# A change to a kernel

A Trainium2 kernel in raw Bass. Each change is traced through the code before it is run; then its result is given, and at the end why.

## The inputs

From the reference program:

~~~python
D_MODEL = 1024
BATCH = 1
SEQ = 1024
DEPTH = 2
MEM_LEN = 256
A_HEADS = 8
A_HEAD_DIM = 64
IDX_HEADS = 4
IDX_DIM = 64
TOPK_MAX = 256
B_HEADS = 4
B_QK_DIM = 64
B_V_DIM = 2 * B_QK_DIM
MIX_WIDTH = A_HEADS * A_HEAD_DIM + B_HEADS * B_V_DIM
MEM_HEADS = 4
MEM_HEAD_DIM = D_MODEL // MEM_HEADS
D_FF = 2816
CONV_WIDTH = 3
ROPE_THETA = 500000.0
ROPE_FRACTION = 4
Q_BLOCK = 128
EPS = 1e-6
SPLITS = (A_HEADS * A_HEAD_DIM, A_HEAD_DIM, A_HEAD_DIM,
          IDX_HEADS * IDX_DIM, IDX_DIM, IDX_HEADS,
          2 * B_HEADS * B_QK_DIM, 2 * B_HEADS * B_QK_DIM, B_HEADS * B_V_DIM)
IN_WIDTH = sum(SPLITS)
kernel_name = 'hybrid_dsa_diffattn_convglu_trunk'
_drawn_inputs = setup_inputs
def setup_inputs(seed: int = 0) -> dict:
    key = jax.random.key(seed)
    ks = jax.random.split(key, 24)
    f32 = jnp.float32
    def nrm(k, shape, scale):
        return jax.random.normal(k, shape, f32) * scale
    def gain(k, shape):
        return 1.0 + 0.02 * jax.random.normal(k, shape, f32)
    offset = jax.random.randint(ks[2], (BATCH, 1), 0, 1024, dtype=jnp.int32)
    positions = offset + jnp.arange(SEQ, dtype=jnp.int32)[None, :]
    return {
        'x': nrm(ks[0], (BATCH, SEQ, D_MODEL), 1.0),
        'mem': nrm(ks[1], (BATCH, MEM_LEN, D_MODEL), 1.0),
        'positions': positions,
        'mix_norm_g': gain(ks[3], (DEPTH, D_MODEL)),
        'w_in': nrm(ks[4], (DEPTH, D_MODEL, IN_WIDTH), D_MODEL ** -0.5),
        'lambda_q1': nrm(ks[5], (DEPTH, B_QK_DIM), 0.1),
        'lambda_k1': nrm(ks[6], (DEPTH, B_QK_DIM), 0.1),
        'lambda_q2': nrm(ks[7], (DEPTH, B_QK_DIM), 0.1),
        'lambda_k2': nrm(ks[8], (DEPTH, B_QK_DIM), 0.1),
        'diff_norm_g': gain(ks[9], (DEPTH, B_V_DIM)),
        'w_out': nrm(ks[10], (DEPTH, MIX_WIDTH, D_MODEL), MIX_WIDTH ** -0.5),
        'mem_attn_norm_g': gain(ks[11], (DEPTH, D_MODEL)),
        'mem_norm_g': gain(ks[12], (DEPTH, D_MODEL)),
        'w_q_mem': nrm(ks[13], (DEPTH, D_MODEL, D_MODEL), D_MODEL ** -0.5),
        'w_kv_mem': nrm(ks[14], (DEPTH, D_MODEL, 2 * D_MODEL), D_MODEL ** -0.5),
        'w_o_mem': nrm(ks[15], (DEPTH, D_MODEL, D_MODEL), D_MODEL ** -0.5),
        'ffn_norm_g': gain(ks[16], (DEPTH, D_MODEL)),
        'w_gate_up': nrm(ks[17], (DEPTH, D_MODEL, 2 * D_FF), D_MODEL ** -0.5),
        'conv_w': nrm(ks[18], (DEPTH, CONV_WIDTH, D_FF), CONV_WIDTH ** -0.5),
        'conv_b': nrm(ks[19], (DEPTH, D_FF), 0.02),
        'w_down': nrm(ks[20], (DEPTH, D_FF, D_MODEL), D_FF ** -0.5),
        'final_norm_g': gain(ks[21], (D_MODEL,)),
    }
def setup_inputs(seed=0):
    import zlib
    import numpy as np
    out = dict(_drawn_inputs(seed))
    spreads = {}
    factors = {'diff_norm_g': 3.555,
     'mem_attn_norm_g': 8.0,
     'mem_norm_g': 8.0,
     'ffn_norm_g': 3.036,
     'conv_b': 4.238,
     'final_norm_g': 2.742}
    for name, (base, spread) in spreads.items():
        noise = np.random.default_rng([zlib.crc32(name.encode()), seed]).standard_normal(out[name].shape)
        drawn = base * np.exp(spread * noise) if base else spread * noise
        out[name] = __import__('jax').numpy.asarray(drawn.astype(out[name].dtype))
    for name, factor in factors.items():
        out[name] = (out[name] * factor).astype(out[name].dtype)
    return out
~~~

## The kernel

This version passes the check below. Parts that the changes do not touch are left out, as marked.

~~~python
from contextlib import ExitStack
import math
import numpy as np
import concourse.bass as bass
from concourse import mybir
DEPTH, T, D, MEM, F = 2, 1024, 1024, 256, 2816
P = 128
KC = D // P
NB = T // P
HALF = 512
A_HEADS, DH, I_HEADS, B_HEADS = 8, 64, 4, 4
TOPK = 256
# ... lines 13 to 31 left out
G_CB, G_CW, G_LAM = 33, 33 + NF, 33 + 4 * NF
# ... lines 33 to 176 left out
TAB_STEPS = 12
REFUSED = 16384.0
NORMS = 3
def program(nc, x, mem, pos, cols, gfin, w_in, w_out, w_q, w_kv, w_o, w_gu, w_dn, ident_in, vecs_in, cmask_in, h_spill, qk_spill, v_spill, cs_spill, act_spill, xm_spill, kv_spill, out):
# ... lines 181 to 183 left out
    with ctx:
# ... lines 185 to 189 left out
        AB_W = 18496
# ... lines 191 to 242 left out
        cs_raw = ab("cs_raw", [P, 2, T], start=AB_W - 2 * T)
# ... lines 244 to 278 left out
        ang = ab("ang", [P, T], start=0)
        turns_i = ab("turns_i", [P, T], i32)
        turns = ab("turns", [P, T])
# ... lines 282 to 284 left out
        lam_vec = ab("lam_vec", [P, DEPTH, 4 * DH])
        lam_j = ab("lam_j", [P, 2, DH])
        coff = [CONST]
        def cst(name, shape, dt=f32):
            t = at(name, shape, dt, coff[0])
            coff[0] += (int(np.prod(shape[1:])) * (1 if dt == u8 else 4) + 31) // 32 * 32
            return t
        ident_r, cmask_r = cst("ident_r", [P, P], f32r), cst("cmask_r", [P, P], f32r)
        ident, cmask = ident_r[:, :].bitcast(f32), cmask_r[:, :].bitcast(f32)
        ones = cst("ones", [P, P])
        vecs = cst("vecs", [P, 1])
        gf = cst("gf", [P, KC])
        packs = cst("packs", [P, DEPTH, G_LAM])
        eps = cst("eps", [P, 1])
        lam_s, lam_e, lam = cst("lam_s", [P, 2 * DEPTH]), cst("lam_e", [P, 2 * DEPTH]), cst("lam", [P, DEPTH])
        g_diff = cst("g_diff", [P, DEPTH])
        rcol_l, rcol = cst("rcol_l", [P, NB]), cst("rcol", [P, NB])
        junk = [cst(f"junk{k}", [P, (BY_VEC[-1 - k] + 1) * P], u8) for k in range(2)]
        kept = at("kept", [P, HALF], f32, coff[0])
        above = cst("above", [P, sum(qb + 1 for qb in BY_ACT) * P], u8)
        nsel = len(SEL)
        thr_i = cst("thr_i", [P, nsel], i32)
        nv = len(BY_VEC)
        search_at = TAB + 512
        (probe, base_p, over, need, below, keys_n, refused, fewest) = (
            at(n, [P, nsel], f32, search_at + 32 * k) for k, n in enumerate(("probe", "base_p", "over", "need", "below", "keys_n", "refused", "fewest")))
        (top, below_zero, low_scale, low_bias, low) = (
            at(n, [P, nsel], f32, search_at + 320 + 32 * k) for k, n in enumerate(("top", "below_zero", "low_scale", "low_bias", "low")))
        top_i, low_i, key, flip = (at(n, [P, nsel], i32, search_at + 480 + 32 * k) for k, n in enumerate(("top_i", "low_i", "key", "flip")))
        cnt, ties_ok = cst("cnt", [P, nsel]), cst("ties_ok", [P, nsel])
        nbb, smb = (cst(n, [P, 2, 2]) for n in ("nbb", "smb"))
        rcb = at("rcb", [P, B_HEADS * NB, 2], f32, TAB)
        ratio = cst("ratio", [P, 2])
        ssb, rsb = (at(n, [P, B_HEADS * NB], f32, TAB + 256 + 128 * k) for k, n in enumerate(("ssb", "rsb")))
        mxa, nba, sma, rca = (cst(n, [P, 2, 4]) for n in ("mxa", "nba", "sma", "rca"))
        qs, nqs = cst("qs", [P, NB]), cst("nqs", [P, NB])
# ... lines 321 to 327 stand in the diff
        ps = [ctx.enter_context(nc.psum_tensor(f"ps{s}", [P, T], f32)) for s in range(SETS)]
        sems = {}
        def sem(name):
            sems[name] = ctx.enter_context(nc.semaphore(name))
            return sems[name]
        const_dma, ident_dma, pos_dma, const_done, tab_step, out_dma = (
            sem(n) for n in ("const_dma", "ident_dma", "pos_dma", "const_done", "tab_step", "out_dma"))
        x_dma = [sem(f"x_dma{tb}") for tb in range(NB)]
        full = [sem(f"full{s}") for s in range(SETS)]
        drained = [sem(f"drained{s}") for s in range(SETS)]
        w_dma = [sem(f"w_dma{s}") for s in range(2)]
        (hi_done, lo_done, sq_done, acc_done, y_done, xhi_done, xlo_done, pack_dma, spill_dma, mem_dma,
         dve_step, src_done, idx_done, exb_done, xm_done, kvhi_done, kvlo_done, qmhi_done, pthi_done, rcolm_ready, sum_pool, xm_out, ab_ready, rca_ready,
         rstd_ready, exa_done, pa_pool, pa_dve, root_done, lam_step, ms_done, memn_done, out_read, nbm_ready, pm_ready,
         gate_c, conv_done, silu_done, ahi_done, alo_done, rsm_done, sum_done, phi_done, plo_done, product_done, first_kept, second_read, c12_read, c21_read, gate_done, ga_done, xraw_done, xsum_done, up_read, qhi_done, qlo_done, vb_read, v_out, idx_dma, idx_rest, qa_dma, probe_done, count_done, low_done, thr_done, halves_go,
         cs_out, cs_in, rcol_step, rcol_ready, xs_read, scaled) = (sem(n) for n in (
             "hi_done", "lo_done", "sq_done", "acc_done", "y_done", "xhi_done", "xlo_done", "pack_dma", "spill_dma",
             "mem_dma", "dve_step", "src_done", "idx_done",
             "exb_done", "xm_done", "kvhi_done", "kvlo_done", "qmhi_done", "pthi_done", "rcolm_ready", "sum_pool", "xm_out", "ab_ready", "rca_ready", "rstd_ready", "exa_done", "pa_pool", "pa_dve", "root_done", "lam_step", "ms_done",
             "memn_done", "out_read", "nbm_ready", "pm_ready", "gate_c", "conv_done", "silu_done",
             "ahi_done", "alo_done", "rsm_done", "sum_done", "phi_done", "plo_done", "product_done", "first_kept", "second_read", "c12_read", "c21_read", "gate_done", "ga_done", "xraw_done", "xsum_done", "up_read", "qhi_done", "qlo_done", "vb_read", "v_out", "idx_dma", "idx_rest",
             "qa_dma", "probe_done", "count_done", "low_done", "thr_done", "halves_go", "cs_out", "cs_in", "rcol_step", "rcol_ready", "xs_read", "scaled"))
        stack_dma = [sem(f"stack_dma{k}") for k in range(2)]
        v_dma = [sem(f"v_dma{k}") for k in range(2)]
        qa_last = sem("qa_last")
        xm_dma = sem("xm_dma")
        fr_dma = [sem(f"fr_dma{k}") for k in range(2)]
        kv_out = [sem(f"kv_out{k}") for k in range(2)]
        kv_in = [sem(f"kv_in{k}") for k in range(2)]
        hi_out = [sem(f"hi_out{k}") for k in range(2)]
        lo_out = [sem(f"lo_out{k}") for k in range(2)]
        back_dma = [sem(f"back_dma{k}") for k in range(2)]
        gu_dma = [sem(f"gu_dma{k}") for k in range(2)]
        act_out = [sem(f"act_out{k}") for k in range(2)]
        act_in = [sem(f"act_in{k}") for k in range(KC)]
        NR = len(TILES)
        per_layer = {
# ... lines 365 to 374 left out
            xhi_done: 5 * KC + NBL, xlo_done: 4 * KC + NBL, xs_read: KC - 1,
            stack_dma[0]: 16 * 36, stack_dma[1]: 16 * 36, back_dma[0]: 16 * 4, back_dma[1]: 16 * 4}
        per_layer.update({act_in[k]: 16 * len(range(k, NF, KC)) for k in range(KC)})
        X_MIX, X_OUT, X_QM, X_FF = 0, KC, 2 * KC, 3 * KC
        now = {"layer": 0}
        def after(eng, s, n):
            v = now["layer"] * per_layer[s] + n
            if v > 0:
                eng.wait_ge(s, v)
# ... lines 384 to 391 left out
        def wait_unit(eng, g):
            l, n = divmod(g, U)
            kind, i, _, _ = UNITS[n]
            if kind == "vb" and i[1] == 0:
                eng.wait_ge(vb_read, per_layer[vb_read] * l + i[0] + 1)
# ... lines 397 to 487 left out
        def _(sp):
# ... lines 489 to 510 left out
            def load_index():
                after(sp, spill_dma, 16 * KC)
                after(sp, xlo_done, KC)
# ... lines 514 to 681 left out
                    wait_drained(sp, ("VB", 1, 1))
                    sp.dma_start(v_spill[2:4, :, :].rearrange("h p t -> p h t"), vt[:, :, :]).then_inc(v_out, 16)
            now["layer"] = DEPTH - 1
            for tb in range(NB):
                wait_drained(sp, ("Y", tb))
                sp.dma_start(out[0, tb * P:(tb + 1) * P, :], tok_out[:, tb, :]).then_inc(out_dma, 16)
            sp.wait_ge(out_dma, 16 * NB)
        @block.gpsimd
        def _(pool):
            def split_lo(g):
                if g >= DEPTH * U:
                    return
                s, c = g % 2, UNITS[g % U][3]
                if g % U in (DOWN, DOWN + 1):
                    wait_product(pool, NQ - (2 if g % U == DOWN else 1))
                elif g >= 2:
                    wait_unit(pool, g - 2)
                if g % U in POOL_SPLITS:
                    pool.wait_ge(w_dma[s], 16 * (g // 2 + 1))
                    for ks in parts(g % U):
                        w = slice(ks[0] * c, (ks[-1] + 1) * c)
                        nc.gpsimd.tensor_copy(w_hi[s][:, w], raw[s][:, w]).then_inc(hi_done, 1)
                for i, ks in enumerate(parts(g % U)):
                    pool.wait_ge(hi_done, splits(g, i))
                    w = slice(ks[0] * c, (ks[-1] + 1) * c)
                    nc.gpsimd.tensor_tensor(w_lo[s][:, w], raw[s][:, w], w_hi[s][:, w].bitcast(f32), ALU.subtract).then_inc(lo_done, 1)
            def first_sum(q):
                dst, (x0, x1, op) = wait_sum_operands(pool, q), sum_operands(q)
                nc.gpsimd.tensor_tensor(dst, x0, x1, op).then_inc(sum_pool, 1)
            def scale_up(f):
                wait_drained(pool, ("GU", f))
                nc.gpsimd.tensor_tensor(up[:, 0:HALF], up[:, 0:HALF], rstd_f[:, 0:HALF], ALU.mult).then_inc(scaled, 1)
            def gate_up(f):
                after(pool, silu_done, f + 1)
                if f:
                    after(pool, scaled, f)
                    after(pool, c12_read, f)
                else:
                    wait_drained(pool, ("unit", U_AT["up", 0]))
                nc.gpsimd.tensor_tensor(cv[:, f % 2, :], cv[:, f % 2, :], up[:, :], ALU.mult).then_inc(ga_done, 1)
            def normalise_probabilities():
                for v, (qb, g) in enumerate(a_units()):
                    n = (qb + 1) * P
                    for i in range(N_POOL):
                        after(pool, rca_ready, 4 * v + i + 1)
                        nc.gpsimd.tensor_scalar(p_a[:, g, i, 0:n], p_a[:, g, i, 0:n], rca[:, v % 2, i:i + 1], None, ALU.mult).then_inc(pa_pool, 1)
            split_lo(0)
            for l in range(DEPTH):
                now["layer"] = l
                for n in range(1, U + 1):
                    if n == DOWN:
                        first_sum(0)
                        first_sum(1)
                        gate_up(0)
                        for f in range(1, NF - 1):
                            scale_up(f)
                            gate_up(f)
                    split_lo(l * U + n)
                    if n == N_PROJ:
                        normalise_probabilities()
                    if n == DOWN:
                        scale_up(NF - 1)
                    if n == DOWN + 1:
                        gate_up(NF - 1)
        @block.scalar
        def _(act):
            now["layer"] = 0
            A = nc.scalar.activation
            def split_hi(n):
                g = now["layer"] * U + n
                if g >= DEPTH * U:
                    return
                s, c = g % 2, UNITS[g % U][3]
                act.wait_ge(w_dma[s], 16 * (g // 2 + 1))
                if g % U in (DOWN, DOWN + 1):
                    wait_product(act, NQ - (2 if g % U == DOWN else 1))
                elif g >= 2:
                    wait_unit(act, g - 2)
# ... lines 760 to 773 left out
            def root(i):
                job = ("ssq", i)
                wait_full(act, job)
                A(rstds[i][:, :], bank(job)[:, :], ACT.Ln, scale=1.0 / D, bias=eps[:, 0:1]).then_inc(drained_of(job), 1)
                wait_drained(act, job)
                A(rstds[i][:, :], rstds[i][:, :], ACT.Exp, scale=-0.5).then_inc(rstd_ready, 1)
            def root_columns(i):
                job, r = ("ssqc", i), now["layer"] + i // NORMS
                wait_full(act, job)
                A(rcol_l[:, :], bank(job)[:, 0:NB], ACT.Ln, scale=1.0 / D, bias=eps[:, 0:1]).then_inc(drained_of(job), 1)
# ... lines 784 to 789 left out
            def roots_in():
                rows, cols = ("ssq", 0), ("ssqc", 0)
                wait_full(act, rows)
                A(rstd_in[:, :], bank(rows)[:, :], ACT.Ln, scale=1.0 / D, bias=eps[:, 0:1]).then_inc(drained_of(rows), 1)
                wait_full(act, cols)
                A(rcol_l[:, :], bank(cols)[:, 0:NB], ACT.Ln, scale=1.0 / D, bias=eps[:, 0:1]).then_inc(drained_of(cols), 1)
# ... lines 796 to 808 left out
            def evacuate_v(h, qb):
# ... lines 810 to 815 left out
                A(sq_junk[:, u % 4, :], src, ACT.Square, scale=rcb[:, u, 0:1], accum_out=ssb[:, at_col:at_col + 1]).then_inc(drained_of(job), 1)
            rounds = [0]
            def count_above():
                r = rounds[0] = rounds[0] + 1
                after(act, probe_done, r)
                keys = high_keys if r <= 16 else low_keys
                a = 0
                for b, qb in enumerate(BY_ACT):
                    w = (qb + 1) * P
                    A(signs[:, a:a + w], keys(nv + b), ACT.Sign, scale=-1.0, bias=probe[:, nv + b:nv + b + 1],
                      accum_out=below[:, nv + b:nv + b + 1]).then_inc(count_done, 1)
                    a += w
                if r == 16:
                    lower_halves()
            def lower_halves():
                act.wait_ge(halves_go, now["layer"] + 1)
                act.wait_ge(cs_out, 16)
                for b, qb in reversed(list(enumerate(SEL))):
                    w = (qb + 1) * P
                    half = score[:, SO[qb]:SO[qb] + w].bitcast(u16).rearrange("p (n h) -> p n h", h=2)[:, :, 0]
                    A(low_keys(b), half, ACT.Identity, scale=low_scale[:, b:b + 1], bias=low_bias[:, b:b + 1]).then_inc(low_done, 1)
            act.dma_start(ident_f[:, :], ident_in).then_inc(ident_dma, 16)
            act.dma_start(vecs[:, :], vecs_in).then_inc(pos_dma, 16)
            act.dma_start(pos_i[:, :], pos).then_inc(pos_dma, 16)
            act.dma_start(packs[:, :, :], cols[:, :, 0:G_LAM].rearrange("l p c -> p l c")).then_inc(pack_dma, 16)
            act.dma_start(cmask_f[:, :], cmask_in).then_inc(const_dma, 16)
            act.dma_start(gf[:, :], gfin).then_inc(const_dma, 16)
            act.dma_start(lam_vec[:, :, :], cols[:, :, G_LAM:G_W].rearrange("l p c -> p l c")).then_inc(const_dma, 16)
            for tb in range(NB):
                job = ("X", tb)
                wait_full(act, job)
                A(h_t[:, :, tb * P:(tb + 1) * P], bank(job)[:, :].rearrange("p (k t) -> p k t", t=P), ACT.Copy).then_inc(drained_of(job), 1)
            for tb in range(NB - SETS, NB):
                wait_drained(act, ("X", tb))
            act.wait_ge(pack_dma, 16)
            for k in range(KC):
# ... lines 852 to 857 stand in the diff
                now["layer"] = l
                pack = packs[:, l, :]
                rounds[0] = 0
# ... lines 861 to 869 stand in the diff
                    act.dma_start(cs_spill[:, :, :], cs_raw[:, :, :]).then_inc(cs_out, 16)
                    act.dma_start(mem_tok[:, :, :], mem[0, :, :].rearrange("(b p) d -> p b d", p=P)).then_inc(mem_dma, 16)
                def memory_scales():
                    act.wait_ge(mem_dma, 16)
                    for b in range(2):
                        A(xm_st[0][:, b, :], mem_tok[:, b, :], ACT.Square, accum_out=ssm[:, b:b + 1]).then_inc(ms_done, 1)
                    act.wait_ge(ms_done, 2)
                    A(sdm[:, :], ssm[:, :], ACT.Ln, scale=1.0 / D, bias=eps[:, 0:1]).then_inc(ms_done, 1)
                    act.wait_ge(ms_done, 3)
                    A(rsm[:, :], sdm[:, :], ACT.Exp, scale=-0.5).then_inc(ms_done, 1)
                def high_part(r):
                    n, slot = TILES[r], r % 2
                    rows = rows_of(r)
                    if UNITS[n][0] in FROM_PSUM:
                        wait_full(act, ("unit", n))
                        src = bank(("unit", n))
                    else:
                        after(act, src_done, r + 1)
                        src = source(r)
                    after(act, qlo_done, r - 1)
                    after(act, hi_out[slot], 16 * (r // 2))
                    A(t_hi[slot][rows, :], src[rows, :], ACT.Copy).then_inc(qhi_done, 1)
                def index_relus(blocks, c):
                    for qb in blocks:
                        w = (qb + 1) * P
                        for h in range(I_HEADS):
                            job = ("I", qb, h)
                            wait_full(act, job)
                            after(act, idx_done, c - 1 if c >= 2 else 0)
                            A(relu_b[:, c % 2, 0:w], bank(job)[:, 0:w], ACT.Relu, scale=DH ** -0.5 * I_HEADS ** -0.5).then_inc(drained_of(job), 1)
                            c += 1
                    return c
                def values(p):
                    dst = (v_pair, vt)[p]
                    after(act, idx_done, len(SEL) * I_HEADS)
                    after(act, qlo_done, section_tiles(U_AT["rb", 1]))
# ... lines 906 to 936 left out
                for ev in b_events()[:-B_LATE]:
                    if ev[0] == "S" and ev[3] == 1:
                        h, qb = ev[1], ev[2]
                        u, n = STEP_AT[h, qb], (qb + 1) * P
                        for c in range(2):
                            wait_drained(act, ("S", h, qb, c))
                            A(exps(2 * u + c)[:, 0:n], exps(2 * u + c)[:, 0:n], ACT.Exp, scale=-1.0, bias=nbb[:, u % 2, c:c + 1],
                              accum_out=smb[:, u % 2, c:c + 1]).then_inc(exb_done, 1)
# ... lines 945 to 950 left out
                def root_heads():
                    for step in STEPS[-4:]:
                        wait_drained(act, ("V", *step))
                    A(ssb[:, :], ssb[:, :], ACT.Sqrt, scale=1.0 / P, bias=eps[:, 0:1]).then_inc(root_done, 1)
                units = a_units()
                for ev in a_events():
                    v = units.index((ev[1], ev[2])) if ev[0] in ("SA", "TA") else None
                    if ev[0] == "SA":
# ... lines 959 to 961 left out
                        A(p_a[:, g, i, 0:n], p_a[:, g, i, 0:n], ACT.Exp, scale=-1.0, bias=nba[:, v % 2, i:i + 1],
                          accum_out=sma[:, v % 2, i:i + 1]).then_inc(exa_done, 1)
# ... lines 964 to 980 left out
                                A(xs_hi[:, k, :], mixed[:, k, :], ACT.Copy).then_inc(xhi_done, 1)
                wait_drained(act, ("VA", 0))
                for k in OUT_ORDER[3:]:
                    A(xs_hi[:, k, :], mixed[:, k, :], ACT.Copy).then_inc(xhi_done, 1)
                split_hi(U_AT["out", 1])
                for n, k in enumerate(OUT_ORDER):
                    after(act, xlo_done, KC + n + 1)
                    after(act, back_dma[n % 2], 16 * (n // 2))
                    act.dma_start(h_t[:, k, :], h_spill[k, :, :]).then_inc(back_dma[n % 2], 16)
                for k in range(2):
                    after(act, kv_out[k], 16 * KC)
                for i in range(2):
                    act.dma_start(kv_raw[:, i, :, :], kv_spill[KC * i:KC * (i + 1), :, :].rearrange("f p c -> p f c")).then_inc(kv_in[i], 16)
                for m in range(KC):
                    if m:
                        split_hi(U_AT["out", m] + 1)
                    if m in (3, 4):
                        after(act, kv_in[m - 3], 16)
                        for k in (0, 4):
                            A((km_hi, vm_hi)[m - 3][:, k:k + 4, :], kv_raw[:, m - 3, k:k + 4, :], ACT.Copy).then_inc(kvhi_done, 1)
                    if m >= 2:
                        for k in range(0 if m == 2 else m - 1, m):
                            wait_drained(act, ("unit", U_AT["out", k]))
                            square(NORMS * l + 1, k)
                for k in range(KC - 1):
                    after(act, out_read, k + 1)
                    gained(l, G_MQ, k)
                wait_full(act, ("unit", U_AT["out", KC - 1]))
                wait_drained(act, ("unit", U_AT["out", KC - 1]))
                gained(l, G_MQ, KC - 1)
                square(NORMS * l + 1, KC - 1)
                def mem_exps(h):
                    if h >= 2:
                        wait_full(act, ("TM", h - 2, 1))
                    for c in range(2):
                        job = ("SM", h, c)
# ... lines 1017 to 1023 stand in the diff
                        split_hi(U_AT["qm", i] + 1)
                        wait_full(act, ("unit", U_AT["qm", i]))
                        if i >= 4:
                            wait_full(act, ("SM", (i - 4) // 2, 1))
                        A(q_hi[:, i % 4, :], bank(("unit", U_AT["qm", i]))[:, :], ACT.Copy).then_inc(qmhi_done, 1)
                    elif kind == "ssqc":
                        root_columns(i)
                    elif kind == "SM":
                        mem_exps(i)
                    elif kind == "TM":
                        if i >= 2:
                            wait_full(act, ("VM", i - 2, 1))
                        for b in range(2):
                            wait_full(act, ("TM", i, b))
                            A(ptm(i, b)[0], bank(("TM", i, b))[:, :], ACT.Copy).then_inc(pthi_done, 1)
                    else:
                        for d in range(2):
                            wait_full(act, ("VM", i, d))
                            A(xs_hi[:, 2 * i + d, :], bank(("VM", i, d))[:, :], ACT.Copy).then_inc(xhi_done, 1)
                def raw_parts(blocks):
                    for b in blocks:
                        kind, k = b
                        if b not in RAW_FIRST:
                            continue
                        if kind == "X1":
                            after(act, up_read, k + 1)
                        kk, half = (4 + k, 1) if kind == "X3" else (k, 0)
                        A(block_at(2, b), h_quarter(kk, half), ACT.Copy,
                          scale=packs[:, l, G_FF + kk:G_FF + kk + 1]).then_inc(xraw_done, 1)
                def high_blocks(blocks):
                    for b in blocks:
                        kind, k = b
                        after(act, xsum_done, SUM_FIRST.index(b) + 1)
                        src, at = block_at(2, b), {"X6": G_FF + k, "X7": G_FF + 4 + k}.get(kind)
                        if at is None:
# ... lines 1059 to 1077 left out
                def gate_conv(f):
# ... lines 1079 to 1081 left out
                    A(cv[:, f % 2, :], gs[:, 2:T + 2], ACT.Identity, scale=pack[:, G_CW + 2 * NF + f:G_CW + 2 * NF + f + 1],
                      bias=pack[:, G_CB + f:G_CB + f + 1]).then_inc(gate_c, 1)
# ... lines 1084 to 1136 left out
                for g, ng in enumerate(FG):
                    for m in range(KC):
# ... lines 1139 to 1144 left out
                        if m == 0 and l + 1 < DEPTH:
                            act.wait_ge(cs_out, 16)
                            after(act, alo_done, NF)
                            act.dma_start(cs_raw[:, :, :], cs_spill[:, :, :]).then_inc(cs_in, 16)
# ... lines 1149 to 1158 left out
        def _(dve):
# ... lines 1160 to 1162 left out
            def link(ins):
                step[0] += 1
                ins.then_inc(dve_step, 1)
                dve.wait_ge(dve_step, step[0])
                return step[0]
# ... lines 1168 to 1176 left out
            def gained_low(l, at, hi_at, k):
                dve.wait_ge(xhi_done, l * per_layer[xhi_done] + hi_at + k + 1)
                V.scalar_tensor_tensor(xs_lo[:, k, :], h_t[:, k, :], packs[:, l, at + k:at + k + 1], xs_hi[:, k, :].bitcast(f32),
                                       ALU.mult, ALU.subtract).then_inc(xlo_done, 1)
# ... lines 1181 to 1194 left out
            def prepare(n):
                kinds = [UNITS[TILES[r]][0] for r in TILES_OF[n]]
                if kinds in (["ra"] * 2, ["rb"] * 2):
                    rotate(kinds[0], *((cos_t, sin_t) if kinds[0] == "ra" else (cs_raw[:, 0, :], cs_raw[:, 1, :])))
# ... lines 1199 to 1224 left out
            def tab(ins):
                tw[0] += 1
                ins.then_inc(tab_step, 1)
                dve.wait_ge(tab_step, tw[0])
# ... lines 1229 to 1231 left out
            tab(V.tensor_copy(turns[:, :], pos_i[:, :]))
            tab(V.tensor_scalar(ang[:, :], turns[:, :], vecs[:, 0:1], None, ALU.mult))
            tab(V.tensor_scalar(turns_i[:, :], ang[:, :], 1.0 / (2 * math.pi), None, ALU.mult))
            tab(V.tensor_copy(turns[:, :], turns_i[:, :]))
            c1, c2 = 6.28125, 0.0019350051879882812
            c3 = 2 * math.pi - c1 - c2
            for c in (c1, c2, c3):
                tab(V.scalar_tensor_tensor(ang[:, :], turns[:, :], -c, ang[:, :], ALU.mult, ALU.add))
            tab(V.tensor_scalar(ang[:, :], ang[:, :], 3.1415925, -3.1415925, ALU.min, ALU.max))
            tab(V.tensor_scalar(neg_ang[:, :], ang[:, :], -1.0, None, ALU.mult))
            tab(V.tensor_tensor(turns[:, :], ang[:, :], neg_ang[:, :], ALU.max))
            tab(V.tensor_scalar(turns[:, :], turns[:, :], -1.0, math.pi / 2, ALU.mult, ALU.add))
            tab(V.tensor_scalar(turns[:, :], turns[:, :], math.pi / 2, -math.pi / 2, ALU.min, ALU.max))
            assert tw[0] == TAB_STEPS
            dve.wait_ge(const_dma, 48)
            V.tensor_copy(cmask_r[:, :], cmask_f[:, :]).then_inc(const_done, 1)
            for l in range(DEPTH):
                for i in range(2):
                    a, c = 2 * DH * i, 2 * l + i
                    V.tensor_tensor_reduce(out=lam_j[:, i, :], in0=lam_vec[:, l, a:a + DH], in1=lam_vec[:, l, a + DH:a + 2 * DH], scale=1.0,
                                           scalar=0.0, op0=ALU.mult, op1=ALU.add, accum_out=lam_s[:, c:c + 1]).then_inc(lam_step, 1)
# ... lines 1253 to 1259 left out
            for l in range(DEPTH):
                init = 0.8 - 0.6 * math.exp(-0.3 * l)
                lam_l = lam[:, l:l + 1]
                link(V.tensor_tensor(lam_l, lam_e[:, 2 * l + 1:2 * l + 2], lam_e[:, 2 * l:2 * l + 1], ALU.subtract))
                link(V.tensor_scalar(lam_l, lam_l, -init, None, ALU.add))
                mark(V.tensor_scalar(g_diff[:, l:l + 1], packs[:, l, G_DIFF:G_DIFF + 1], 1.0 - init, None, ALU.mult))
            for l in range(DEPTH):
# ... lines 1267 to 1269 left out
                if l == 0:
                    dve.wait_ge(tab_step, TAB_STEPS + 2)
# ... lines 1272 to 1274 left out
                mark(V.tensor_tensor(cos_t[:, :], cs_raw[:, 0, :], rstd_in[:, :], ALU.mult))
                link(V.tensor_tensor(sin_t[:, :], cs_raw[:, 1, :], rstd_in[:, :], ALU.mult))
# ... lines 1277 to 1280 left out
                def first_masks():
                    link(V.memset(score[:, 0:SO[SEL[0]]], 0.0))
# ... lines 1283 to 1296 left out
                def count(b):
# ... lines 1298 to 1301 left out
                    m = mark(V.tensor_scalar(junk[(nv - 1 - b) % 2][:, 0:w], keys(b), probe[:, b:b + 1], None, ALU.is_lt,
                                             ALU.add, accum_out=below[:, b:b + 1]))
                    at["count"] = at.get("count", [m])[-1:] + [m]
                def next_probes():
# ... lines 1306 to 1309 left out
                    link(V.tensor_tensor(over[:, :], below[:, :], need[:, :], ALU.is_gt))
# ... lines 1311 to 1317 left out
                def upper_found():
                    dve.wait_ge(dve_step, at["probe"])
                    link(V.tensor_scalar(top[:, :], probe[:, :], 0.5, None, ALU.add))
                    at["probe"] = link(V.tensor_scalar(below_zero[:, :], top[:, :], 0.0, None, ALU.is_lt))
                    mark(V.tensor_scalar(low_scale[:, :], below_zero[:, :], -2.0, 1.0, ALU.mult, ALU.add))
                    link(V.tensor_scalar(low_bias[:, :], below_zero[:, :], 65535.0, None, ALU.mult))
                    dve.sem_inc(halves_go, 1)
                    dve.wait_ge(dve_step, at["fewest"])
                    link(V.tensor_tensor(need[:, :], need[:, :], fewest[:, :], ALU.subtract))
                    link(V.scalar_tensor_tensor(need[:, :], need[:, :], -REFUSED, keys_n[:, :], ALU.add, ALU.add))
# ... lines 1328 to 1344 left out
                def threshold():
                    dve.wait_ge(dve_step, at["probe"])
                    mark(V.tensor_scalar(low[:, :], probe[:, :], 0.5, None, ALU.add))
                    link(V.tensor_copy(top_i[:, :], top[:, :]))
                    link(V.tensor_copy(low_i[:, :], low[:, :]))
                    link(V.scalar_tensor_tensor(key[:, :], top_i[:, :], 16, low_i[:, :], ALU.logical_shift_left, ALU.bitwise_or))
                    link(V.tensor_scalar(flip[:, :], key[:, :], 31, 0x7FFFFFFF, ALU.arith_shift_right, ALU.bitwise_and))
                    link(V.tensor_tensor(thr_i[:, :], key[:, :], flip[:, :], ALU.bitwise_xor))
# ... lines 1353 to 1356 left out
                def keys_of(qb):
# ... lines 1358 to 1361 left out
                    link(V.tensor_scalar(high_keys(SEL.index(qb)), upper, 0.0, 32767.0, ALU.is_lt, ALU.mult))
# ... lines 1363 to 1421 left out
                def selection(b, part):
# ... lines 1423 to 1427 left out
                    if part == 0:
                        mark(V.tensor_scalar(tie[:, 0:n], s, t, None, ALU.is_equal))
                        link(V.tensor_scalar(flag[:, 0:n], s, t, None, ALU.is_gt, ALU.add, accum_out=cnt[:, b:b + 1]))
# ... lines 1431 to 1447 left out
                for u in range(B_HEADS * NB + 1):
# ... lines 1449 to 1453 left out
                    if u < B_HEADS * NB:
                        h, qb = STEPS[u]
                        n = (qb + 1) * P
                        for c in range(2):
                            job = ("S", h, qb, c)
                            wait_full(dve, job)
                            V.tensor_scalar(exps(2 * u + c)[:, 0:n], bank(job)[:, 0:n], nqs[:, qb:qb + 1], None, ALU.mult, ALU.min,
                                            accum_out=nbb[:, u % 2, c:c + 1]).then_inc(drained_of(job), 1)
                    if u:
# ... lines 1463 to 1465 left out
                        link(V.reciprocal(rcb[:, u - 1, :], smb[:, k, :]))
                        link(V.scalar_tensor_tensor(ratio[:, k:k + 1], smb[:, k, 0:1], lam[:, l:l + 1], rcb[:, u - 1, 1:2], ALU.mult, ALU.mult))
# ... lines 1468 to 1481 left out
                def normalise(v, i):
# ... lines 1483 to 1487 left out
                    V.reciprocal(rca[:, v % 2, i:i + 1], sma[:, v % 2, i:i + 1]).then_inc(rca_ready, 1)
                def scale_probabilities(v, i):
# ... lines 1490 to 1492 left out
                    V.tensor_scalar(p_a[:, g, i, 0:n], p_a[:, g, i, 0:n], rca[:, v % 2, i:i + 1], None, ALU.mult).then_inc(pa_dve, 1)
                def scale_head(h):
                    if h == 0:
                        after(dve, root_done, 1)
                        link(V.reciprocal(rsb[:, :], ssb[:, :]))
# ... lines 1498 to 1500 left out
                for ev in a_events():
                    v = units.index((ev[1], ev[2])) if ev[0] in ("SA", "TA") else None
                    if ev[0] == "SA":
# ... lines 1504 to 1510 left out
                        V.tensor_tensor_reduce(out=p_a[:, g, i, 0:n], in0=bank(ev)[:, 0:n], in1=score[:, SO[qb]:SO[qb] + n],
                                               scale=nqs[:, qb:qb + 1], scalar=3.0e38, op0=ALU.add, op1=ALU.min,
                                               accum_out=nba[:, v % 2, i:i + 1]).then_inc(drained_of(ev), 1)
# ... lines 1514 to 1534 left out
                    if ev == ("SA",) + units[-1] + (3,):
                        normalise(*prev)
                        scale_probabilities(*prev)
                        prev = None
                wait_full(dve, a_transposes(*units[-1])[-1])
                for n, k in enumerate(OUT_ORDER):
                    after(dve, xhi_done, KC + n + 1)
                    V.tensor_tensor(xs_lo[:, k, :], mixed[:, k, :], xs_hi[:, k, :].bitcast(f32), ALU.subtract).then_inc(xlo_done, 1)
                def residual(n, m):
                    job = ("unit", n)
                    wait_full(dve, job)
                    V.tensor_tensor(h_t[:, m, :], h_t[:, m, :], bank(job)[:, :], ALU.add).then_inc(drained_of(job), 1)
                for m in range(KC - 1):
                    after(dve, back_dma[OUT_ORDER.index(m) % 2], 16 * (OUT_ORDER.index(m) // 2 + 1))
                    residual(U_AT["out", m], m)
                    if m >= 3:
                        add_square(NORMS * l + 1, m - 2)
                    if m in (4, 5):
                        for i, k in enumerate((0, 4)):
                            after(dve, kvhi_done, 2 * (m - 4) + i + 1)
                            V.tensor_tensor((km_lo, vm_lo)[m - 4][:, k:k + 4, :], kv_raw[:, m - 4, k:k + 4, :],
                                            (km_hi, vm_hi)[m - 4][:, k:k + 4, :].bitcast(f32), ALU.subtract).then_inc(kvlo_done, 1)
                for k in (KC - 3, KC - 2):
                    add_square(NORMS * l + 1, k)
                for k in range(KC - 1):
                    gained_low(l, G_MQ, 2 * KC, k)
                after(dve, back_dma[OUT_ORDER.index(KC - 1) % 2], 16 * (OUT_ORDER.index(KC - 1) // 2 + 1))
                residual(U_AT["out", KC - 1], KC - 1)
                gained_low(l, G_MQ, 2 * KC, KC - 1)
                add_square(NORMS * l + 1, KC - 1)
                def mem_max(h):
                    for c in range(2):
                        job = ("SM", h, c)
                        wait_full(dve, job)
                        link(V.reduce_max(mxm[:, c, :], bank(job)[:, :].rearrange("p (q k) -> p q k", k=MEM), AX.X))
                        V.tensor_tensor(nbm[:, c, :], mxm[:, c, :], nqs_m[:, 4 * c:4 * c + 4], ALU.mult).then_inc(nbm_ready, 1)
# ... lines 1571 to 1577 stand in the diff
                    if kind == "qm":
                        job = ("unit", U_AT["qm", i])
                        after(dve, qmhi_done, i + 1)
                        V.tensor_tensor(q_lo[:, i % 4, :], bank(job)[:, :], q_hi[:, i % 4, :].bitcast(f32), ALU.subtract).then_inc(drained_of(job), 1)
                        if i in (3, 5):
                            mem_normalise(i // 2 - 1 if i == 3 else 1)
                    elif kind == "ssqc":
                        after(dve, rcolm_ready, 1)
                        mark(V.tensor_scalar(qs_m[:, :], rcol_m[:, :], 1.0 / 16.0, None, ALU.mult))
# ... lines 1587 to 1605 stand in the diff
                        if b not in SUM_FIRST:
                            continue
                        dst = block_at(2, b)
                        if b in RAW_FIRST:
                            after(dve, xraw_done, RAW_FIRST.index(b) + 1)
                            kk, half, op = {"X1": (4 + k, 1, ALU.add), "X3": (k, 1, ALU.subtract), "X4": (4 + k, 0, ALU.subtract)}[kind]
                            ins = V.scalar_tensor_tensor(dst, h_quarter(kk, half), packs[:, l, G_FF + kk:G_FF + kk + 1], dst, ALU.mult, op)
                        else:
                            if kind == "X7":
                                if k < 3:
                                    after(dve, up_read, 4 + k + 1)
                                else:
                                    wait_full(dve, ("unit", U_AT["up", 0]))
                            kk = k if kind == "X6" else 4 + k
                            ins = V.tensor_tensor(dst, h_quarter(kk, 0), h_quarter(kk, 1), ALU.add)
                        ins.then_inc(xsum_done, 1)
                def low_blocks(blocks):
                    for b in blocks:
                        kind, k = b
                        after(dve, xhi_done, 4 * KC + blocks_until(b))
                        hi, src = block_at(0, b).bitcast(f32), block_at(2, b)
                        at = {"X6": G_FF + k, "X7": G_FF + 4 + k}.get(kind)
                        if at is None:
                            ins = V.tensor_tensor(block_at(1, b), src, hi, ALU.subtract)
                        else:
                            ins = V.scalar_tensor_tensor(block_at(1, b), src, packs[:, l, at:at + 1], hi, ALU.mult, ALU.subtract)
                        ins.then_inc(xlo_done, 1)
                def product_sum(q):
                    if q % NPR not in SUMS or q >= NQ:
                        return
                    dst, (x0, x1, op) = wait_sum_operands(dve, q), sum_operands(q)
                    V.tensor_tensor(dst, x0, x1, op).then_inc(sum_done, 1)
                def product_lo(q):
                    if q >= NQ:
                        return
                    hi, lo = product_weights(q)
# ... lines 1642 to 1673 left out
                link(V.memset(gs[:, 0:2], 0.0))
# ... lines 1675 to 1690 left out
                for f in range(1, NF):
                    gu, guc = ("GU", f), ("GUc", f)
                    for i in range(NPR):
# ... lines 1694 to 1706 left out
                        elif i == 5:
                            wait_drained(dve, guc)
                            g_ = gs[:, 2 + HALF:2 + T]
                            link(V.tensor_tensor(g_, bank(gu)[:, a_half], kept[:, :], ALU.add))
# ... lines 1711 to 1754 left out
        def _(pe):
# ... lines 1756 to 1843 left out
            for l in range(DEPTH):
# ... lines 1845 to 1848 left out
                project(0, ready=lambda k: after(pe, xlo_done, X_MIX + k + 1))
# ... lines 1850 to 1952 left out
                for m in range(KC):
                    project(U_AT["out", m], ready=(lambda k: after(pe, xlo_done, KC + k + 1)) if m == 0 else None, order=OUT_ORDER if m == 0 else None,
# ... lines 1955 to 1970 left out
                for kind, i in MEMORY:
                    if kind == "qm":
                        project(U_AT["qm", i], ready=(lambda k: after(pe, xlo_done, X_QM + k + 1)) if i == 0 else None)
# ... lines 1974 to 2002 left out
                project(U_AT["gate", 0], ready=lambda k: after(pe, xlo_done, X_FF + N_EARLY + k + 1))
                ssq(2)
                project(U_AT["up", 0], chunk_read=up_read)
                for f in range(1, NF):
                    pair = claim(("GU", f))
                    for i, (kind, to) in enumerate(PRODUCTS):
# ... lines 2009 to 2017 left out
                        for k in range(KC // 2):
                            if f == 1 and kind[0] == "X":
                                after(pe, xlo_done, X_FF + blocks_until((kind, k)))
# ... lines 2021 to 2084 left out
~~~

## The check

Each version is built for the chip and then run in the instruction-level simulator with its race detector on. The run must end, and the outputs must be finite and agree with the reference within bounds. A version can fail by a data race, a semaphore race, a deadlock, NaN or inf, wrong values, a read of memory that it has not written, or a refusal by the build. The simulator fills memory that was never written with NaN and refuses most reads of bytes that still belong to an earlier tile.

## Change 1, to the kernel above

~~~diff
--- before.py
+++ after.py
@@ -321,7 +321,8 @@
         rcol_m, qs_m, nqs_m = (cst(n, [P, NB]) for n in ("rcol_m", "qs_m", "nqs_m"))
         sq_junk = cst("sq_junk", [P, 4, P], u8)
         signs = above[:, :].bitcast(i8)
-        mxm, nbm, smm, rcm = mxa, nba, sma, rca
+        mxm, nbm, rcm = mxa, nba, rca
+        smm = [sma, cst("sma_odd", [P, 2, 4])]
         ssm, sdm, rsm = (cst(n, [P, 2]) for n in ("ssm", "sdm", "rsm"))
         assert base + coff[0] <= nc.sbuf_usable_end, (base + coff[0], nc.sbuf_usable_end)
         thr = thr_i[:, :].bitcast(f32)
@@ -852,6 +853,9 @@
                 gained(0, G_MIX, k)
                 if k == 2:
                     split_hi(0)
+            act.wait_ge(tab_step, TAB_STEPS)
+            A(cs_raw[:, 1, :], ang[:, :], ACT.Sin).then_inc(tab_step, 1)
+            A(cs_raw[:, 0, :], turns[:, :], ACT.Sin).then_inc(tab_step, 1)
             for k in range(KC):
                 square(0, k)
             for l in range(DEPTH):
@@ -861,9 +865,6 @@
                 split_hi(1)
                 roots_in()
                 if l == 0:
-                    act.wait_ge(tab_step, TAB_STEPS)
-                    A(cs_raw[:, 1, :], ang[:, :], ACT.Sin).then_inc(tab_step, 1)
-                    A(cs_raw[:, 0, :], turns[:, :], ACT.Sin).then_inc(tab_step, 1)
                     act.wait_ge(lam_step, 2 * DEPTH)
                     A(lam_e[:, :], lam_s[:, :], ACT.Exp).then_inc(lam_step, 1)
                     act.wait_ge(tab_step, TAB_STEPS + 2)
@@ -1017,7 +1018,7 @@
                         after(act, nbm_ready, 2 * h + c + 1)
                         for i in range(4):
                             ins = A(pm_at(h, c)[:, i, :], bank(job)[:, i * MEM:(i + 1) * MEM], ACT.Exp, scale=qs_m[:, 4 * c + i:4 * c + i + 1],
-                                    bias=nbm[:, c, i:i + 1], accum_out=smm[:, c, i:i + 1])
+                                    bias=nbm[:, c, i:i + 1], accum_out=smm[h % 2][:, c, i:i + 1])
                         ins.then_inc(drained_of(job), 1)
                 for kind, i in MEMORY:
                     if kind == "qm":
@@ -1571,7 +1572,7 @@
                 def mem_normalise(h):
                     for c in range(2):
                         wait_drained(dve, ("SM", h, c))
-                        link(V.reciprocal(rcm[:, c, :], smm[:, c, :]))
+                        link(V.reciprocal(rcm[:, c, :], smm[h % 2][:, c, :]))
                         V.tensor_tensor(pm_at(h, c)[:, :, :], pm_at(h, c)[:, :, :], rcm[:, c, :].unsqueeze(2).to_broadcast([P, 4, MEM]),
                                         ALU.mult).then_inc(pm_ready, 1)
                 for kind, i in MEMORY:
@@ -1587,19 +1588,21 @@
                         link(V.tensor_scalar(nqs_m[:, :], rcol_m[:, :], -1.0 / 16.0, None, ALU.mult))
                     elif kind == "SM":
                         mem_max(i)
+                        if i == 3:
+                            mem_normalise(2)
                     elif kind == "TM":
                         for b in range(2):
                             after(dve, pthi_done, 2 * i + b + 1)
                             hi, lo = ptm(i, b)
                             V.tensor_tensor(lo, bank(("TM", i, b))[:, :], hi.bitcast(f32), ALU.subtract).then_inc(drained_of(("TM", i, b)), 1)
                     else:
+                        if i == 1:
+                            mem_normalise(3)
                         for d in range(2):
                             job = ("VM", i, d)
                             after(dve, xhi_done, 3 * KC + 2 * i + d + 1)
                             V.tensor_tensor(xs_lo[:, 2 * i + d, :], bank(job)[:, :], xs_hi[:, 2 * i + d, :].bitcast(f32),
                                             ALU.subtract).then_inc(drained_of(job), 1)
-                        if i < 2:
-                            mem_normalise(i + 2)
                 def sum_blocks(blocks):
                     for b in blocks:
                         kind, k = b
~~~

### Trace

**Step 1. The hunks in order.**
- Hunk 1 keeps `mxm`, `nbm` and `rcm` as aliases. It turns `smm` into a list of `sma` and a new constant `sma_odd`, [P, 2, 4] f32.
- Hunks 2 and 3 move the `tab_step` wait and the two `ACT.Sin` writes of `cs_raw` on ScalarE. They leave the place after `roots_in()` and now stand ahead of `square(0, k)`.
- Hunk 4 makes `mem_exps(h)` accumulate into `smm[h % 2]`.
- Hunk 5 makes `mem_normalise(h)` read `smm[h % 2]`.
- Hunk 6 moves `mem_normalise(2)` from after the VM 0 body to after `mem_max(3)`. It moves `mem_normalise(3)` from after the VM 1 body to before it.

**Step 2. Space and operands.** `sma_odd` has 8 f32 per partition: (8 * 4 + 31) // 32 * 32 = 32 bytes. It is allocated before the assert on `nc.sbuf_usable_end`. The base is in left-out lines, so the total cannot be formed. `smm[h % 2][:, c, i:i + 1]` is [P, 1], the same accumulator form as before, and `smm[h % 2][:, c, :]` is [P, 4], matching `rcm[:, c, :]`. Both printed users of `smm` are converted.

**Step 3. Who writes `sma_odd` before it is read?** Heads 1 and 3 select index 1. For h = 1 and c = 0, the four activations write columns 0 to 3 and the last increments `drained_of(job)`. `mem_normalise(1)` waits with `wait_drained(dve, ("SM", h, c))` and then reads those four columns. ScalarE is strict FIFO, so the last completion covers the first three. Nothing unwritten is read.

**Step 4. Semaphore values of the moved Sin.** The DVE `tab` chain raises `tab_step` to 12, waiting on each value. ScalarE waits for 12 and adds one twice, giving 14. DVE waits for `TAB_STEPS + 2` = 14 at l = 0, and ScalarE keeps its own wait for 14 after the `lam_e` exponential. No increment of ScalarE can come before 12, so no DVE wait inside the chain can be met by a wrong increment. `ang` and `turns` are final at 12.

**Step 5. Can the early wait close a cycle?** ScalarE now needs all 12 table steps before its first square. The question is whether DVE needs a square before the chain.
- The first printed step copies `pos_i`, whose DMA is issued by ScalarE at the start, well above the new wait.
- A DVE wait on `gained(0, ...)` would also be satisfied, since those eight calls stand above the moved lines.
- Only an `add_square(0, ...)` ahead of the chain would deadlock.

The lines around the definition of `tab` (1199 to 1224, 1229 to 1231) and the seven after the lambda reductions (1253 to 1259) are left out. The layer-0 sums must come before DVE waits for `lam_e`, because ScalarE reaches that exponential only after `roots_in`. The seven lines between the reductions and the lambda arithmetic are a possible place for them. The printed code shows no cycle, but this remains open.

**Step 6. Does early Sin overwrite live bytes?** `cs_raw` takes the last 2 * 1024 words of the region, 16448 to 18495. `ang` starts at 0, with `turns_i` and `turns` behind it. Before the moved lines, ScalarE has waited for the last `SETS` X jobs to drain, so the input transposes have finished reading token tiles. What could still matter is a square buffer or startup tile at the tail; that placement is left out. In the old order all eight squares preceded Sin on ScalarE, so this protection is no longer given by order. The later reader on DVE is ordered by 14, and `cs_spill` is issued after the 14 wait on ScalarE.

**Step 7. Where SM 3 stands in `MEMORY`.** The list is left out, but the old code constrains it. Suppose SM 3 preceded VM 0. ScalarE would run `mem_exps(3)` before its VM 0 copies, and DVE's VM 0 body waits on those through `xhi_done`. The single `smm` would then hold head 3's sums before old `mem_normalise(2)` read it, giving wrong values. The starting version passes, so SM 3 follows VM 0.

**Step 8. Is `nbm` overwritten while `mem_exps(2)` reads it?** Formerly the drained wait in `mem_normalise(2)` stood before `mem_max(3)`; now it comes after. `nbm[:, c, :]` still has one copy per c. With VM 0 between SM 2 and SM 3, DVE waits for `xhi_done` at 3 * KC + 1 and 3 * KC + 2. ScalarE makes those increments after all eight activations of `mem_exps(2)`, in strict FIFO order. So `nbm` has been read before `mem_max(3)` writes it. Heads 0 and 1 are normalised at qm 3 and qm 5 as before.

**Step 9. Reuse of the sums.** `mem_exps(3)` may now run as soon as `nbm_ready` reaches 7 and 8, while `mem_normalise(2)` reads `smm[0]`. It writes `smm[1]`, so the two are disjoint. `mem_exps(2)` reusing index 0 waits for TM(0, 1), which consumes probabilities normalised by head 0. `mem_exps(3)` waits for TM(1, 1) in the same way. `rcm` is used on DVE alone, and each `link` orders the reciprocal before the multiply.

**Step 10. Does the delayed normalisation block TM 2?** PE's TM 2 needs head 2 normalised. If the order were VM 0, TM 2, SM 3, DVE would stand in TM 2 waiting for `pthi_done` before producing it: a deadlock. If it is VM 0, SM 3, TM 2, `mem_max(3)` needs only the scores, then head 2 is normalised and TM 2 goes on. The printed lines do not settle this. The extra sum buffer fits the second order, where head 3's exponentials overlap head 2's normalisation.

**Step 11. Head 3 before VM 1.** `mem_normalise(3)` waits only for SM(3, c). ScalarE reaches those exponentials before its VM 1 copies, and they need TM(1, 1), an earlier product. DVE does not withhold anything they need. `pm_ready` still rises 5, 6 for head 2 and 7, 8 for head 3, so a counting wait keeps its meaning.

**Step 12. Weighing.** No certain fault follows. The riskiest new access is `mem_max(3)` writing `nbm` without the old drained wait; it is closed by DVE's VM 0 wait on `xhi_done`. Remaining risks are a deadlock from TM 2 before SM 3 or from early DVE sums, then a tail overlap with `cs_raw`. The forecast is a pass.

Verdict before the run: it passes the check (chance of passing: 77 in 100).

### Result

The version passed the check. It also gave the right result on a Trainium2 chip.

## Why change 1 passed

A near version failed with a data race:

~~~text
RaceCondition: Single-core race (core 0)
READ(sma_184) without proper synchronization with prior op WRITE(sma_184) which is Activation instruction #583, but this READ is only synchronized with Activation instructions through #582.
Prior Instruction I-3697 : ACT Activation wait:S[nbm_ready]>=7 out=[dt.float32@pm_odd0_112_set:[[1024, 128], [1, 256]], dt.float32@sma_184_set:[[8, 128], [1, 1]]] in=[dt.float32@ps2_set:[[1024, 128], [1, 256]], dt.float32@nba_183_set:[[8, 128], [1, 1]], dt.float32@qs_m_189_set:[[8, 128], [1, 1]], 0] func=ActivationFunctionType.Exp 
[cut]
~~~

From that version to this one:

~~~diff
--- before.py
+++ after.py
@@ -322,5 +322,6 @@
         sq_junk = cst("sq_junk", [P, 4, P], u8)
         signs = above[:, :].bitcast(i8)
-        mxm, nbm, smm, rcm = mxa, nba, sma, rca
+        mxm, nbm, rcm = mxa, nba, rca
+        smm = [sma, cst("sma_odd", [P, 2, 4])]
         ssm, sdm, rsm = (cst(n, [P, 2]) for n in ("ssm", "sdm", "rsm"))
         assert base + coff[0] <= nc.sbuf_usable_end, (base + coff[0], nc.sbuf_usable_end)
@@ -719,5 +720,4 @@
                 else:
                     wait_drained(pool, ("unit", U_AT["up", 0]))
-                    after(pool, xlo_done, per_layer[xlo_done])
                 nc.gpsimd.tensor_tensor(cv[:, f % 2, :], cv[:, f % 2, :], up[:, :], ALU.mult).then_inc(ga_done, 1)
             def normalise_probabilities():
@@ -1019,5 +1019,5 @@
                         for i in range(4):
                             ins = A(pm_at(h, c)[:, i, :], bank(job)[:, i * MEM:(i + 1) * MEM], ACT.Exp, scale=qs_m[:, 4 * c + i:4 * c + i + 1],
-                                    bias=nbm[:, c, i:i + 1], accum_out=smm[:, c, i:i + 1])
+                                    bias=nbm[:, c, i:i + 1], accum_out=smm[h % 2][:, c, i:i + 1])
                         ins.then_inc(drained_of(job), 1)
                 for kind, i in MEMORY:
@@ -1573,5 +1573,5 @@
                     for c in range(2):
                         wait_drained(dve, ("SM", h, c))
-                        link(V.reciprocal(rcm[:, c, :], smm[:, c, :]))
+                        link(V.reciprocal(rcm[:, c, :], smm[h % 2][:, c, :]))
                         V.tensor_tensor(pm_at(h, c)[:, :, :], pm_at(h, c)[:, :, :], rcm[:, c, :].unsqueeze(2).to_broadcast([P, 4, MEM]),
                                         ALU.mult).then_inc(pm_ready, 1)
~~~

The weakest place is head 2's reciprocal, now issued after `mem_max(3)`. For head 3, `mem_max` raises `nbm_ready` to 7 and 8. ScalarE may then start `mem_exps(3)` while DVE has yet to read head 2's sums.

The near version kept one `smm`, an alias of `sma`. Its message names the write: an Exp with `wait:S[nbm_ready]>=7`, output `pm_odd0`, accumulator `sma_184`. Since 2 * 3 + 0 + 1 = 7, this is `mem_exps(3)` at c = 0. The unordered read is not printed. The only reader of `smm` in the printed lines is `V.reciprocal(rcm[:, c, :], smm[:, c, :])`, and head 3's own read waits for this write, so the read is the one in `mem_normalise(2)` at c = 0, synchronised only through #582. `wait_drained(dve, ("SM", h, c))` for head 2 covers head 2's writes and says nothing of head 3's.

In this version `smm = [sma, cst("sma_odd", [P, 2, 4])]`, with `smm[h % 2]` at writer and reader, sends head 3 to `sma_odd` and head 2 to `sma`. The diff also drops a wait of Pool on `xlo_done` in `gate_up`; that line touches no sums and has no part in this race. In the starting kernel `mem_normalise(2)` stood in the VM 0 body. Its linked reads preceded `mem_max(3)`, so value 7 could not come before them.

The rule comes from the message and the code: a drained wait orders only the writes made before its increment, so a later writer needs its own ordering or other bytes.

The trace in hindsight. The forecast was right. Step 9 decided it: `mem_exps(3)` may run at `nbm_ready` 7 and 8 and writes `smm[1]` beside the read of `smm[0]`.

Step 9's "`rcm` is used on DVE alone" holds for the name and for the memory phase, but not for the bytes over the whole kernel: `rcm` is `rca`, which Pool reads in `normalise_probabilities`. That is an earlier phase.

Step 12 ranks the `nbm` write as riskiest; the near run failed on the sums instead.

Steps 5, 6 and 10 rested on left-out lines, and steps 7 and 8 inferred the order of `MEMORY` from the starting version's pass. The result settles the deadlock doubts about early sums and TM 2, and the checker found no conflict for the early `cs_raw` writes.

To carry over. When a normalisation moves behind the step that releases the next head's exponentials, check that the next head's accumulator writes go to other bytes than the sums still to be read. The drained wait for the current head does not cover them.
